# A change to a kernel

A Trainium2 kernel in raw Bass. Each change is traced through the code before it is run; then its result is given, and at the end why.

## The inputs

From the reference program:

~~~python
D_MODEL = 1024
BATCH = 1
SEQ = 256
DEPTH = 1
N_MEM = 256
HEAD_DIM = 64
FOX_HEADS = D_MODEL // HEAD_DIM
FOX_W = FOX_HEADS * HEAD_DIM
SB_HEADS = D_MODEL // HEAD_DIM
SB_W = SB_HEADS * HEAD_DIM
LRU_W = D_MODEL
LRU_BLOCKS = D_MODEL // HEAD_DIM
LRU_BW = LRU_W // LRU_BLOCKS
LRU_CONV = 4
LRU_C = 8.0
MEM_HEADS = 4
MEM_HD = D_MODEL // MEM_HEADS
MEM_W = MEM_HEADS * MEM_HD
N_BRANCH = 4
BRANCH_W = D_MODEL
D_FF = ((8 * D_MODEL // 3 + 255) // 256) * 256
FFN_CONV = 3
Q_BLOCK = 128
EPS = 1e-6
N_IN = 3 * FOX_W + FOX_HEADS + 2 * LRU_W + 3 * SB_W + MEM_W + N_BRANCH * D_MODEL
DEPTH_2 = 2
GRID_W = 64
CTX_LEN = 256
N_HEADS = 8
N_KV_HEADS = 2
HEAD_DIM_2 = 128
Q_PER_KV = N_HEADS // N_KV_HEADS
ROPE_THETA = 10000.0
GLA_HEADS = 4
GLA_DK = D_MODEL // 2 // GLA_HEADS
GLA_DV = D_MODEL // GLA_HEADS
GLA_RANK = 16
GLA_TAU = 16.0
GLA_CHUNK = 64
CONV_CH = D_MODEL
CONV_WIDTH = 31
D_FF_2 = -(-8 * D_MODEL // (3 * 256)) * 256
ALPHA = (2.0 * DEPTH_2) ** 0.25
def setup_inputs(seed=0):
    out = dict(first_inputs(seed))
    for name, value in second_inputs(seed + 1).items():
        if name != "x":
            out[name + "_2"] = value
    return out
def setup_inputs(seed=0):
    import zlib
    import numpy as np
    out = dict(_drawn_inputs(seed))
    spreads = {}
    factors = {'attn_norm_g': 6.676,
     'mem_norm_g': 8.0,
     'fox_q_norm_g': 8.0,
     'fox_k_norm_g': 8.0,
     'lru_conv_b': 5.65,
     'lru_b_a': 8.0,
     'lru_b_x': 8.0,
     'mem_q_norm_g': 8.0,
     'mem_k_norm_g': 8.0,
     'b_gate': 8.0,
     'ffn_norm_g': 4.93,
     'ffn_conv_b': 8.0,
     'ctx_2': 8.0,
     'c_ctx_2': 8.0,
     'b_ada_2': 6.706,
     'q_norm_2': 8.0,
     'k_norm_2': 8.0,
     'w_att_o_2': 7.4,
     'gla_w_a2_2': 8.0,
     'gla_b_a_2': 8.0,
     'gla_norm_2': 8.0,
     'conv_b_dw_2': 8.0,
     'conv_ln_g_2': 8.0,
     'conv_ln_b_2': 8.0}
    for name, (base, spread) in spreads.items():
        noise = np.random.default_rng([zlib.crc32(name.encode()), seed]).standard_normal(out[name].shape)
        drawn = base * np.exp(spread * noise) if base else spread * noise
        out[name] = jnp.asarray(drawn.astype(out[name].dtype))
    for name, factor in factors.items():
        out[name] = (out[name] * factor).astype(out[name].dtype)
    return out
~~~

## The kernel

This version passes the check below. Parts that the changes do not touch are left out, as marked.

~~~python
from contextlib import ExitStack
import numpy as np
import concourse.bass as bass
from concourse import mybir
F32 = mybir.dt.float32
BF16 = mybir.dt.bfloat16
U32 = mybir.dt.uint32
ALU = mybir.AluOpType
ACT = mybir.ActivationFunctionType
AX = mybir.AxisListType.X
P = 128
D = 1024
KC = D // P
S = 256
T2 = 2 * S
CTX = slice(0, S)
XS = slice(S, T2)
# ... lines 18 to 20 left out
EPS = 1e-6
# ... lines 22 to 24 left out
FW = 112
# ... lines 26 to 29 left out
ACT_SET_SIGMOID = 2
ACT_SET_LN_EXP = 6
# ... lines 32 to 35 left out
def first_column(layer):
    return 0 if layer < LAYERS - 1 else S
def norm_column(kind, layer):
    return 0 if kind == "ln_mixer" else first_column(layer)
def phases():
    full = KC * P
    out = [("prepare", 0, 1, []), ("forget", 0, 1, []),
           ("fox_first", 0, 1, [full] * 3), ("fox", 0, 7, [full] * 3), ("fox_last", 0, 1, []),
           ("lru_in", 0, 8, [full, full, 2 * P]),
           ("stick_first", 0, 1, [full] * 3), ("stick", 0, 7, [full] * 3), ("stick_last", 0, 1, []),
           ("memory_first", 0, 1, [full] * 6), ("memory", 0, 3, [full] * 6), ("memory_last", 0, 1, []),
           ("merge1", 0, 8, [full] * 8), ("out1", 0, 2, [full] * 4),
           ("norm_ffn1", 0, 1, []), ("up1", 0, 11, [full] * 4),
           ("down1", 0, 4, [full, full, 6 * P] * 2)]
    for l in range(LAYERS):
        out += [("ln_mixer", l, 1, []),
                ("attend_first", l, 1, [full] * 4), ("attend", l, 1, [full] * 6), ("attend_last", l, 1, [full] * 2),
# ... lines 53 to 55 left out
                ("ln_ffn", l, 1, []), ("up2", l, 11, [full] * 4),
                ("down2", l, 4, [full, full, 6 * P] * 2), ("post_ffn", l, 1, [])]
    return out
def column_layout(names_widths):
    at, out = 0, {}
    for name, width in names_widths:
# ... lines 62 to 75 stand in the diff
          ("strict_big", 3 * P), ("levels", len(LEVELS) * P), ("twice_ident", P), ("cos", S), ("sin", S),
          ("run_f", T2), ("run_b", T2)]
CCOL, N_CONSTS = column_layout(CONSTS)
EARLY_CONSTS = CCOL["mean128"]
# ... lines 80 to 84 left out
    def sem(self, name):
        if name not in self.sems:
            self.sems[name] = self.ctx.enter_context(self.nc.semaphore(name))
        return self.sems[name]
class Step:
    def __init__(self, tally, plan, number, turn):
        self.tally, self.plan, self.number, self.turn = tally, plan, number, turn
        self.made = {}
        self.layer = plan[number][1]
        kind = plan[number][0]
# ... lines 95 to 97 left out
        self.next = 0 if kind.endswith("_first") else turn + 1
# ... lines 99 to 104 left out
    def done(self, name, k=0):
        return self.tally.sem(name), (self.start(name) + (k + 1)) * self.unit(name)
    def before(self, name, k=0):
# ... lines 108 to 116 left out
    def tick(self, name):
        self.made[name] = self.made.get(name, 0) + 1
        row = self.tally.seen.setdefault(name, {})
        row[self.number] = row.get(self.number, 0) + 1
        return self.tally.sem(name), self.unit(name)
def program(nc, params, consts, stream, ada, cond, x_in, mem_in, ctx_in, out, counted):
    plan = phases()
    with ExitStack() as ctx:
        tally = Tally(nc, ctx, counted)
        def sb(name, *shape):
            return ctx.enter_context(nc.sbuf_tensor(name, [P, *shape], F32))
        X = sb("X", KC, T2)
        H = sb("H", KC, T2)
        YG = sb("YG", 3 * KC * T2)
        MX = sb("MX", KC, T2)
        SQ = sb("SQ", KC, T2)
        WORK = sb("WORK", 6144)
        PR = sb("PR", N_PARAMS)
        CN = sb("CN", N_CONSTS)
        slots = sb("W", SLOTS, KC, P)
        W = [slots[:, u] for u in range(SLOTS)]
        small = sb("small", 64)
        MODS = [sb(f"MOD{l}", ADA_TILES, 2) for l in range(LAYERS)]
        ada_sums = sb("ada_sums", ADA_MERGE, 2)
        tile_sum = sb("tile_sum", T2)
        lru_c = sb("lru_c", KC)
        bank = [ctx.enter_context(nc.psum_tensor(f"bank{b}", [P, 512], F32)) for b in range(8)]
# ... lines 144 to 148 left out
        def const(name, width=P, rows=P, at=0):
            return CN[0:rows, CCOL[name] + at:CCOL[name] + at + width]
        def par(name, c=0, rows=P):
            return PR[0:rows, bass.ds(PCOL[name] + c, 1)]
        def work(at, *shape):
            n = int(np.prod(shape))
            v = WORK[:, at:at + n]
            if len(shape) == 2:
                v = v.rearrange("p (a b) -> p a b", a=shape[0])
            return v
        def wide(ap, n):
            return ap.broadcast_to([ap.shape[0], ap.shape[1], n])
        ident = const("ident")
# ... lines 162 to 167 left out
        rstd = work(4096, 2, 512)
        vt = work(5120, 4, P)
        kn2 = work(2560, 2, S)
        forget_f = sb("forget_f", S)
        ident_b = ctx.enter_context(nc.sbuf_tensor("ident_b", [P, P], BF16))
        causal_b = ctx.enter_context(nc.sbuf_tensor("causal_b", [P, P], BF16))
# ... lines 174 to 177 left out
        block = ctx.enter_context(nc.Block())
        def run(engine, bodies, prologue=None, ahead=(), heads=None):
# ... lines 180 to 193 stand in the diff
                        body(Step(tally, plan, number, 0))
                    else:
                        with engine.Fori(0, turns) as turn:
                            body(Step(tally, plan, number, turn))
                engine.drain().then_inc(tally.sem("phase_done"), 1)
        def soft_max(dve, s, k, logits, segments):
            dve.wait_ge(*s.done("logits", k))
            for j, (o, w) in enumerate(segments):
                mm = dve.tensor_reduce(rowmax[:, k % 2, j:j + 1], logits[:, o:o + w], AX, ALU.max, negate=True)
            mm.then_inc(*s.tick("rowmax"))
        def soft_exp(act, s, k, logits, segments):
            act.wait_ge(*s.done("rowmax", k))
            act.wait_ge(*s.before(f"transposed{k % 2}", k // 2))
            for j, (o, w) in enumerate(segments):
                e = act.activation(probs[:, k % 2, o:o + w], logits[:, o:o + w], ACT.Exp,
                                   bias=rowmax[:, k % 2, j:j + 1], accum_out=rowsum[:, k % 2, j:j + 1])
# ... lines 210 to 247 left out
        def attend_order(s):
            heads = attend_projections(s)
# ... lines 250 to 325 left out
        up_s = work(0, 2, T2)
        up_c = work(1024, 2, T2)
# ... lines 328 to 337 stand in the diff
                if not n:
                    continue
                s = Step(tally, plan, number, 0)
                for u, w in enumerate(widths):
                    slot = u % SLOTS
                    if last_use[slot]:
                        sp.wait_ge(tally.sem("unit"), last_use[slot])
                    sp.dma_start(W[slot][:, 0:w // P, :], stream[first + u, :, 0:w]
# ... lines 346 to 351 stand in the diff
                if turns > 1:
                    with sp.Fori(1, turns) as turn:
                        for u, w in enumerate(widths):
                            sp.wait_ge(tally.sem("unit"), turn * n + (first - n + u + 1))
                            sp.dma_start(W[u][:, 0:w // P, :], stream[turn * n + (first + u), :, 0:w]
# ... lines 357 to 360 left out
            sp.wait_ge(tally.sem("phase_done"), WORKERS * len(plan))
            sp.dma_start(out, X[:, :, XS]).then_inc(tally.sem("stored"), 16)
            sp.wait_ge(tally.sem("stored"), 16)
        @block.tensor
        def _(pe):
            follows = [("ln_ffn", 0), ("ln_ffn", 1), ("ln_mixer", 1)]
# ... lines 367 to 374 left out
            def project_tokens(s, u, outs, col0, tick=True):
                pe.wait_ge(*s.done(f"loaded{u}"))
                for t, o in enumerate(outs):
                    for c in range(KC):
                        m = pe.matmul(o, H[:, c, col0 + t * P:col0 + (t + 1) * P], W[u][:, c, :],
# ... lines 380 to 383 left out
            def mean_square(s, out_ap, cols, name):
                for c in range(KC):
                    pe.wait_ge(*s.done("squared", c))
# ... lines 387 to 397 stand in the diff
                o = [bank[7][64 * k:64 * k + 64, 0:S] for k in range(2)]
                for k in range(2):
# ... lines 400 to 412 left out
            def fox(s):
# ... lines 414 to 429 left out
                if s.projects:
                    pe.wait_ge(*s.before("rstd"))
# ... lines 432 to 435 left out
                    m.then_inc(*s.tick("variance"))
# ... lines 437 to 441 left out
            def lru_in(s):
# ... lines 443 to 452 left out
            def stick(s):
                if s.attends:
# ... lines 455 to 457 left out
                    rows = [slice(64 * k, 64 * k + 64) for k in range(2)]
# ... lines 459 to 524 left out
            def merge1(s):
# ... lines 526 to 566 left out
            def layernorm(s):
                c0 = norm_column(s.plan[s.number][0], s.layer)
                kind = s.plan[s.number][0]
                if kind in ("conv_norm", "post_mixer", "post_ffn"):
                    m = pe.matmul(bank[0][:, 0:T2 - c0], const("mean1024"), tile_sum[:, c0:T2], start=True, stop=True)
# ... lines 572 to 588 left out
            def attend(s):
# ... lines 590 to 592 left out
                for stage, i, part, parts in attend_order(s):
# ... lines 594 to 633 left out
                    elif stage == "logits":
                        g, kind, q = units[i]
# ... lines 636 to 662 left out
            def gla(s):
# ... lines 664 to 753 left out
                m.then_inc(*s.tick("variance"))
            def conv(s):
                cols = slice(first_column(s.layer), T2)
# ... lines 757 to 760 left out
                for b in range(2):
                    pe.wait_ge(*s.before(f"gate{b}"))
                    project(s, 2 + 2 * b, bank[2 + 2 * b][:, 0:n], cols)
                    pe.wait_ge(*s.before(f"mixed{b}"))
                    project(s, 3 + 2 * b, bank[3 + 2 * b][:, 0:n], cols, src=Y2[b])
            run(pe, {"prepare": prepare, "forget": forget, "fox": fox, "lru_in": lru_in,
                     "stick": stick,
                     "memory": memory, "merge1": merge1, "out1": out_tiles, "norm_ffn1": norm_ffn1, "up1": up,
                     "down1": down, "ln_mixer": layernorm, "attend": attend,
# ... lines 770 to 777 stand in the diff
                act.add_instruction(mybir.InstLoadActFuncSet(
                    act_func_set_id=which, name=nc.get_next_instruction_name(),
                    engine=mybir.EngineType.Activation, ins=[], outs=[]))
            def fence(s):
                act.wait_ge(*s.so_far("act"))
            def rsqrt(s, out_ap, mean_ap, tmp, factor=1.0, name="rstd", eps=EPS):
                act.activation(tmp, mean_ap, ACT.Ln, bias=eps).then_inc(*s.tick("act"))
                fence(s)
# ... lines 786 to 793 stand in the diff
                act.activation(y, bank[7][0:FW, 0:S], ACT.Identity, bias=par("bf", 0, FW)).then_inc(*s.tick("act"))
                fence(s)
                act.activation(e, y, ACT.Abs).then_inc(*s.tick("act"))
                fence(s)
# ... lines 798 to 807 stand in the diff
                    act.wait_ge(*s.before("variance"))
                act.activation(sq2[:, j, 0:width], bank[j][:, 0:width], ACT.Square).then_inc(*s.tick("qk_squared"))
            def rstd_pair(s, factors, readers):
                act.wait_ge(*s.done("variance"))
                act.wait_ge(*s.before(readers))
                act.activation(rstd[:, 1, :], bank[3][:, :], ACT.Ln, bias=EPS).then_inc(*s.tick("act"))
                fence(s)
                for j, factor in enumerate(factors):
                    e = act.activation(rstd[:, 0, j * S:(j + 1) * S], rstd[:, 1, j * S:(j + 1) * S], ACT.Exp,
                                       scale=-0.5, bias=float(np.log(factor)))
                e.then_inc(*s.tick("rstd"))
# ... lines 819 to 825 left out
            def fox(s):
# ... lines 827 to 833 left out
                    soft_take(act, s, 0, bank[6], 3 * P)
                    soft_take(act, s, 1, bank[5], 3 * P)
# ... lines 836 to 843 stand in the diff
                act.activation(lru_r[:, bass.ds(i * S, S)], bank[2][:, 0:S], ACT.Sigmoid, bias=par("lru_ba", i))
                act.activation(lru_i[:, bass.ds(i * S, S)], bank[3][:, 0:S], ACT.Sigmoid, bias=par("lru_bx", i))\
# ... lines 846 to 848 left out
                act.activation(lru_t2[:, cs], lru_t2[:, cs], ACT.Tanh, scale=float(np.sqrt(2 / np.pi)))
                act.wait_ge(*s.done("log_a"))
                act.activation(lru_t1[:, cs], lru_r[:, cs], ACT.Tanh)
            def lru_root(s):
                cs = bass.ds(s.next * S, S)
                act.wait_ge(*s.done("one_minus_a2"))
                act.activation(lru_u, lru_u, ACT.Ln).then_inc(*s.tick("act"))
                fence(s)
                act.activation(lru_u, lru_u, ACT.Exp, scale=0.5)
                act.activation(lru_r[:, cs], lru_r[:, cs], ACT.Exp).then_inc(*s.tick("root"))
            def stick(s):
                if s.attends:
                    for k in range(2):
# ... lines 862 to 866 left out
                        act.activation(e, bank[4 + k][:, 0:3 * P], ACT.Abs).then_inc(*s.tick("log_beta"))
                        act.wait_ge(*s.so_far("log_beta"))
                        act.activation(e, e, ACT.Exp, scale=-1.0).then_inc(*s.tick("act"))
                        fence(s)
                        act.activation(e, e, ACT.Ln, bias=1.0).then_inc(*s.tick("log1p"))
# ... lines 872 to 900 left out
            def merge(s, count, width, bias):
                for n in range(count):
                    act.wait_ge(*s.done("unit", 2 * n))
                    act.wait_ge(*s.before(f"mixed{n}"))
                    act.activation(sg[:, n, 0:width], bank[2 * n][:, 0:width], ACT.Sigmoid,
                                   bias=bias(n)).then_inc(*s.tick(f"gate{n}"))
            def merge1(s):
                merge(s, 4, S, lambda n: par("b_gate", s.turn + n * KC))
            def norm_ffn1(s):
                for c in range(KC):
                    act.activation(SQ[:, c, XS], X[:, c, XS], ACT.Square).then_inc(*s.tick("squared"))
                act.wait_ge(*s.done("variance"))
                rsqrt(s, work(0, S), bank[0][:, 0:S], work(512, S))
            def up1(s):
# ... lines 915 to 917 left out
            def up2(s):
                n = T2 - first_column(s.layer)
                for j in range(2):
# ... lines 921 to 927 stand in the diff
                c0 = norm_column(s.plan[s.number][0], s.layer)
                n = T2 - c0
                conv = s.plan[s.number][0] == "conv_norm"
                cen = Y2[2] if conv else H
                for c in range(KC):
                    act.wait_ge(*s.done("centred", c))
                    act.activation(SQ[:, c, c0:T2], cen[:, c, c0:T2], ACT.Square).then_inc(*s.tick("squared"))
                act.wait_ge(*s.done("variance"))
                rsqrt(s, work(0, n), bank[1][:, 0:n], work(512, n))
                if conv:
                    tables(ACT_SET_SIGMOID)
                for c in range(KC):
                    act.wait_ge(*s.done("scaled", c))
                    for part in ([0, 1] if c0 == 0 else [1]):
                        cs = slice(part * S, (part + 1) * S)
                        act.activation(dest[:, c, cs], cen[:, c, cs], ACT.Identity, scale=scale(c, part),
                                       bias=shift(c, part)).then_inc(*s.tick("affine"))
                    if conv:
                        act.wait_ge(*s.so_far("affine"))
                        act.activation(SQ[:, c, c0:T2], cen[:, c, c0:T2], ACT.Sigmoid).then_inc(*s.tick("conv_sig"))
# ... lines 948 to 963 left out
            def attend(s):
                heads, units = attend_projections(s), attend_units(s.layer)
                normed = [f for f, head in enumerate(heads) if head != "v"]
                for stage, i, part, parts in attend_order(s):
                    if stage == "project" and part == parts - 1:
# ... lines 969 to 972 left out
                        else:
                            n = T2 if heads[i] == "k" else T2 - first_column(s.layer)
                            act.wait_ge(*s.before("variance", normed.index(i)))
                            act.activation(sq2[:, 0, 0:n], attend_bank(s, i)[:, 0:n], ACT.Square)\
                               .then_inc(*s.tick("head_squared"))
                    elif stage == "variance":
                        n = T2 if heads[i] == "k" else T2 - first_column(s.layer)
                        act.wait_ge(*s.done("variance", normed.index(i)))
# ... lines 981 to 990 left out
            def gla(s):
# ... lines 992 to 1000 left out
                for func, scale, bias in ((ACT.Abs, 1.0, 0.0), (ACT.Exp, -1.0, 0.0), (ACT.Ln, 1.0, 1.0)):
                    fence(s)
                    for d in range(2):
                        e = (gtmp, gtmp2)[d]
                        act.activation(e, dist[:, d, :] if func == ACT.Abs else e, func, scale=scale, bias=bias)\
                           .then_inc(*s.tick("gate_ln" if func == ACT.Ln else "act"))
                act.wait_ge(*s.done("unit", 2))
                act.activation(gq[:, c0:T2], bank[0][:, 0:n], ACT.Copy, scale=P ** -0.5).then_inc(*s.tick("q_taken"))
# ... lines 1009 to 1022 left out
                act.activation(kw[:, :, :], kw[:, :, :], ACT.Exp, scale=1 / GLA_TAU).then_inc(*s.tick("kw_exp"))
# ... lines 1024 to 1045 left out
                for u in range(2):
                    act.wait_ge(*s.done("unit", 5 + u))
                    act.activation(gr[:, u, 0:n], bank[6 + u][:, 0:n], ACT.Exp, scale=-1.0).then_inc(*s.tick("r_exp"))
                act.wait_ge(*s.done("gla_out"))
                for e in range(2):
                    act.activation(dist[:, e, 0:n], bank[6 + e][:, 0:n], ACT.Square).then_inc(*s.tick("gla_squared"))
                act.wait_ge(*s.done("variance"))
                rsqrt(s, eq[:, 0:n], bank[0][:, 0:n], ek[:, 0:n], 1.0, "gla_rstd")
            def conv(s):
                n = T2 - first_column(s.layer)
                act.wait_ge(*s.done("unit", 1))
                act.wait_ge(*s.before("glu"))
                act.activation(conv_sg[:, 0:n], bank[1][:, 0:n], ACT.Sigmoid).then_inc(*s.tick("glu_sig"))
                for b in range(2):
                    act.wait_ge(*s.done("unit", 2 + 2 * b))
                    act.wait_ge(*s.before(f"mixed{b}"))
                    act.activation(sg2[:, b, 0:n], bank[2 + 2 * b][:, 0:n], ACT.Sigmoid).then_inc(*s.tick(f"gate{b}"))
            bodies = {"prepare": prepare, "forget": forget, "fox": fox, "lru_in": lru_in,
                      "stick": stick, "memory": memory, "merge1": merge1, "norm_ffn1": norm_ffn1, "up1": up1,
                      "ln_mixer": ln_mixer, "attend": attend, "gla": gla,
                      "conv": conv, "conv_norm": conv_norm, "post_mixer": post_mixer, "ln_ffn": ln_ffn,
                      "up2": up2, "post_ffn": post_ffn}
            sets = {"prepare": ACT_SET_LN_EXP, "lru_in": ACT_SET_SIGMOID, "stick_first": ACT_SET_LN_EXP,
                    "merge1": ACT_SET_SIGMOID,
# ... lines 1070 to 1109 stand in the diff
                link(s, dve.reciprocal(t, t))
                link(s, dve.tensor_tensor(t, t, e, ALU.mult))
                link(s, dve.tensor_tensor(w, t, t, ALU.mult))
                link(s, dve.tensor_scalar(q, w, 2.0 / 19, 2.0 / 17, ALU.mult, ALU.add))
                for n in range(15, 0, -2):
                    link(s, dve.tensor_tensor(q, q, w, ALU.mult))
                    link(s, dve.tensor_scalar(q, q, 2.0 / n, None, ALU.add))
                link(s, dve.tensor_tensor(q, q, t, ALU.mult))
                lam = PR[:, PCOL["lru_lam"]:PCOL["lru_lam"] + KC]
# ... lines 1119 to 1126 stand in the diff
                r = slice(64 * k, 64 * k + 64)
                dve.tensor_copy(y[r, s.now, :], bank[7][r, 0:S]).then_inc(*s.tick(f"taken_out{k}"))
            def fox(s):
# ... lines 1130 to 1134 left out
                if s.projects:
# ... lines 1136 to 1141 left out
                    dve.wait_ge(*s.done("rstd"))
                    for k, rows in enumerate((slice(0, 64), slice(64, P))):
                        o = dve.scalar_tensor_tensor(qn2[rows, k, :], bank[0][rows, 0:S], PR[rows, PCOL["fox_qg"]:PCOL["fox_qg"] + 1],
                                                     rstd[rows, 0, 0:S], ALU.mult, ALU.mult)
                    o.then_inc(*s.tick("q_taken"))
                    for k, rows in enumerate((slice(0, 64), slice(64, P))):
                        o = dve.scalar_tensor_tensor(kn2[rows, k, :], bank[1][rows, 0:S], PR[rows, PCOL["fox_kg"]:PCOL["fox_kg"] + 1],
                                                     rstd[rows, 0, S:T2], ALU.mult, ALU.mult)
# ... lines 1150 to 1153 left out
            def lru_in(s):
# ... lines 1155 to 1157 left out
                link(s, dve.tensor_scalar(xc, bank[0][:, 0:S], par("lru_w", i + 3 * KC), par("lru_b", i),
                                          ALU.mult, ALU.add))
# ... lines 1160 to 1162 left out
                    o = dve.scalar_tensor_tensor(part, bank[0][:, 0:S - sh], par("lru_w", i + tap * KC), part,
                                                 ALU.mult, ALU.add)
# ... lines 1165 to 1192 left out
            def stick(s):
                if s.projects:
                    lru_square(s)
                if s.attends:
                    for k in range(2):
# ... lines 1198 to 1200 left out
                        dve.tensor_tensor(e, e, const("strict", 3 * P), ALU.mult).then_inc(*s.tick("softplus"))
# ... lines 1202 to 1218 left out
            def memory(s):
# ... lines 1220 to 1225 left out
                if s.projects:
                    dve.wait_ge(*s.done("rstd"))
                    for u in range(2):
                        o = dve.scalar_tensor_tensor(kn[:, u * S:(u + 1) * S], bank[0][:, u * S:(u + 1) * S],
                                                     par("mem_kg", u), rstd[:, 0, 0:S], ALU.mult, ALU.mult)
                    o.then_inc(*s.tick("k_taken"))
                    for u in range(2):
# ... lines 1233 to 1239 stand in the diff
                u = k % ADA_SLOTS
                dve.wait_ge(tally.sem("ada_done"), n + (k + 1))
# ... lines 1242 to 1251 left out
            def merge(s, count, cols):
                w = T2 - cols.start
                for n in range(count):
                    dve.wait_ge(*s.done("unit", 2 * n + 1))
                    dve.wait_ge(*s.done(f"gate{n}"))
                    dest = MX[:, s.turn, cols]
# ... lines 1258 to 1260 left out
                    else:
                        link(s, dve.tensor_tensor(sg[:, n, 0:w], sg[:, n, 0:w], bank[2 * n + 1][:, 0:w], ALU.mult))
                        dve.tensor_tensor(dest, dest, sg[:, n, 0:w], ALU.add).then_inc(*s.tick(f"mixed{n}"))
# ... lines 1264 to 1267 left out
            def merge1(s):
                merge(s, 4, XS)
            def merge2(s):
                c0 = first_column(s.layer)
                for j in range(2):
# ... lines 1273 to 1276 left out
                    dve.tensor_tensor(MX[:, tile, c0:T2], MX[:, tile, c0:T2], g, ALU.add)\
                       .then_inc(*s.tick(f"mixed{j}"))
            def out1(s):
                for u in range(4):
# ... lines 1281 to 1287 stand in the diff
                ada_keep(n, 1, n - ADA_TILES, 2, 8 + 11 + 1)
            def down1(s):
                n = s.turn * ADA_DOWN + (ADA_TILES + ADA_UP * 11 + 2)
                for j in range(2):
                    dve.wait_ge(*s.done("unit", 3 * j + 2))
                    t = X[:, s.turn * 2 + j, XS]
                    dve.tensor_tensor(t, t, bank[j][:, 0:S], ALU.add).then_inc(*s.tick(f"added{j}"))
# ... lines 1295 to 1319 left out
            def norm_ffn1(s):
                dve.wait_ge(*s.done("rstd"))
# ... lines 1322 to 1324 left out
            def up1(s):
                for j in range(2):
# ... lines 1327 to 1334 left out
                    dve.scalar_tensor_tensor(c[:, 2:S], g[:, 0:S - 2], par("ffn_w", f), c[:, 2:S],
                                             ALU.mult, ALU.add).then_inc(*s.tick(f"gate_conv{j}"))
# ... lines 1337 to 1343 left out
            def up2(s):
# ... lines 1345 to 1361 left out
            def layernorm(s):
                c0 = norm_column(s.plan[s.number][0], s.layer)
                n = T2 - c0
                kind = s.plan[s.number][0]
                src, cen = (Y2[2], Y2[2]) if kind == "conv_norm" else (X, H)
# ... lines 1367 to 1383 left out
            def attend(s):
                c0 = first_column(s.layer)
                cos, sin = const("cos", S), const("sin", S)
                heads, units = attend_projections(s), attend_units(s.layer)
                normed = [f for f, head in enumerate(heads) if head != "v"]
                for stage, i, part, parts in attend_order(s):
                    if stage in ("variance", "rotate"):
                        n = T2 if heads[i] == "k" else T2 - c0
                        dest = att_ks[s.next % 2] if heads[i] == "k" else att_q[:, heads[i], c0:T2]
                    if stage == "variance":
                        gain = par(f"kg{s.layer}" if heads[i] == "k" else f"qg{s.layer}")
# ... lines 1395 to 1413 left out
                    elif stage == "values":
                        g, kind, q = units[i]
# ... lines 1416 to 1515 left out
            def conv(s):
# ... lines 1517 to 1527 left out
                for tap in range(CONV):
                    src, w = padded[:, parts, tap:tap + S], par(f"conv_w{s.layer}", s.turn + tap * KC)
# ... lines 1530 to 1541 left out
                link(s, dve.tensor_tensor(total, total, sums[0], ALU.add))
                for b in range(2):
                    dve.wait_ge(*s.done("unit", 3 + 2 * b))
                    dve.wait_ge(*s.done(f"gate{b}"))
                    dest, gates = MX[:, s.turn, c0:T2], sg2[:, b, 0:n]
                    if b == 0:
                        dve.tensor_tensor(dest, gates, bank[3][:, 0:n], ALU.mult).then_inc(*s.tick("mixed0"))
                        dve.wait_ge(*s.done("mixed0"))
                    else:
                        link(s, dve.tensor_tensor(gates, gates, bank[5][:, 0:n], ALU.mult))
                        dve.tensor_tensor(dest, dest, gates, ALU.add).then_inc(*s.tick("mixed1"))
            run(dve, {"prepare": prepare, "forget": forget, "fox": fox, "lru_in": lru_in,
                      "stick": stick, "memory": memory, "merge1": merge1, "out1": out1, "norm_ffn1": norm_ffn1,
                      "up1": up1, "down1": down1, "ln_mixer": layernorm,
# ... lines 1556 to 1562 stand in the diff
                pool.nop().then_inc(tally.sem(name), 1)
            number = {kind: n for n, (kind, layer, _, _) in reversed(list(enumerate(plan)))}
            pool.wait_ge(tally.sem("phase_done"), WORKERS * number["memory_first"])
            pool.dma_start(MX[:, :, CTX], cond).then_inc(tally.sem("cond_loaded"), 16)
            pool.wait_ge(tally.sem("phase_done"), WORKERS * number["merge1"])
# ... lines 1568 to 1575 left out
def unit(w, col, width=P):
    rows = w.shape[0]
# ... lines 1578 to 1633 left out
def parameters(a):
# ... lines 1635 to 1639 left out
    wf = np.zeros((P, KC, FW), np.float32)
    bf = np.zeros((FW, 1), np.float32)
# ... lines 1642 to 1646 left out
    put("fox_qg", np.tile(a["fox_q_norm_g"][0], 2)[:, None])
    put("fox_kg", np.tile(a["fox_k_norm_g"][0], 2)[:, None])
# ... lines 1649 to 1665 left out
def constants():
# ... lines 1667 to 1701 left out
    rows = np.arange(P)[:, None] % 64
# ... lines 1703 to 1709 left out
def kernel(**inputs):
# ... lines 1711 to 1718 left out
    def build(counted):
        nc = bacc.Bacc("TRN2", target_bir_lowering=False, num_devices=1)
        ins = {k: nc.dram_tensor(k, v.shape, F32, kind="ExternalInput").ap() for k, v in arrays.items()}
# ... lines 1722 to 1729 left out
~~~

## The check

Each version is built for the chip and then run in the instruction-level simulator with its race detector on. The run must end, and the outputs must be finite and agree with the reference within bounds. A version can fail by a data race, a semaphore race, a deadlock, NaN or inf, wrong values, a read of memory that it has not written, or a refusal by the build. The simulator fills memory that was never written with NaN and refuses most reads of bytes that still belong to an earlier tile.

## Change 1, to the kernel above

~~~diff
--- before.py
+++ after.py
@@ -62,14 +62,16 @@
         out[name] = at
         at += width
     return out, at
-PARAMS = [("attn_g", KC), ("mem_g", KC), ("wf", KC * FW), ("bf", 1), ("fox_qg", 1), ("fox_kg", 1),
-          ("lru_w", 4 * KC), ("lru_b", KC), ("lru_ba", KC), ("lru_bx", KC), ("lru_lam", KC),
+PARAMS = [("lru_lam", KC), ("attn_g", KC), ("wf", KC * FW), ("bf", 1), ("fox_qg", 1), ("fox_kg", 1),
+          ("mem_g", KC),
+          ("lru_w", 4 * KC), ("lru_b", KC), ("lru_ba", KC), ("lru_bx", KC),
           ("mem_qg", 2), ("mem_kg", 2), ("b_gate", 4 * KC), ("ffn_g", KC), ("ffn_w", 3 * FT), ("ffn_b", FT)]
 for _l in range(LAYERS):
     PARAMS += [(f"b_ada{_l}", 48), (f"qg{_l}", 1), (f"kg{_l}", 1), (f"wglr{_l}", KC * 48), (f"gla_ba{_l}", 8),
                (f"gla_g{_l}", 2), (f"conv_w{_l}", CONV * KC), (f"conv_b{_l}", KC), (f"conv_g{_l}", KC),
                (f"conv_be{_l}", KC), (f"ln1_g{_l}", KC), (f"ln1_b{_l}", KC), (f"ln2_g{_l}", KC), (f"ln2_b{_l}", KC)]
 PCOL, N_PARAMS = column_layout(PARAMS)
+EARLY_PARAMS = PCOL["mem_g"]
 CONSTS = [("ident", P), ("mean1024", P), ("mean64", P), ("causal_neg", P), ("head_mul", 16), ("head_add", 16),
           ("keys_mul", 1), ("keys_add", 1),
           ("mean128", P), ("mean256", P), ("ones", P), ("suffix", P), ("swap", P), ("strict", 3 * P),
@@ -180,14 +182,14 @@
             for number, (kind, layer, turns, _) in enumerate(plan):
                 if number and (kind, layer) not in ahead:
                     engine.wait_ge(tally.sem("phase_done"), WORKERS * number)
-                if kind == "stick_first":
-                    engine.wait_ge(tally.sem("late_inputs"), 32)
+                if kind == "lru_in":
+                    engine.wait_ge(tally.sem("late_inputs"), 48)
                 if kind == "stick":
                     engine.wait_ge(tally.sem("strict_cast"), 1)
                 if prologue is not None:
                     prologue(kind)
                 if heads is not None and kind in heads:
-                    heads[kind]()
+                    heads[kind](layer)
                 body = bodies.get(kind.removesuffix("_first").removesuffix("_last"))
                 if body is not None:
                     if turns == 1:
@@ -328,10 +330,12 @@
         small_f = work(0, 2, S)
         @block.sync
         def _(sp):
-            sp.dma_start(X[:, :, XS], x_in).then_inc(tally.sem("inputs"), 16)
-            sp.dma_start(MX[:, :, CTX], mem_in).then_inc(tally.sem("inputs"), 16)
-            sp.dma_start(CN[:, 0:EARLY_CONSTS], consts[:, 0:EARLY_CONSTS]).then_inc(tally.sem("inputs"), 16)
-            sp.dma_start(PR[:, :], params).then_inc(tally.sem("inputs"), 16)
+            lam = slice(PCOL["lru_lam"], PCOL["lru_lam"] + KC)
+            sp.dma_start(PR[:, lam], params[:, lam]).then_inc(tally.sem("lam_loaded"), 16)
+            for h in range(2):
+                sp.dma_start(X[:, 4 * h:4 * h + 4, XS], x_in[:, 4 * h:4 * h + 4, :]).then_inc(tally.sem(f"x_loaded{h}"), 16)
+            sp.dma_start(CN[:, 0:EARLY_CONSTS], consts[:, 0:EARLY_CONSTS]).then_inc(tally.sem("consts_loaded"), 16)
+            sp.dma_start(PR[:, KC:EARLY_PARAMS], params[:, KC:EARLY_PARAMS]).then_inc(tally.sem("params_loaded"), 16)
             first, last_use = 0, [0] * SLOTS
             for number, (kind, layer, turns, widths) in enumerate(plan):
                 n = len(widths)
@@ -346,6 +350,9 @@
                                  .rearrange("p (c m) -> p c m", m=P)).then_inc(*s.tick(f"loaded{slot}"))
                     last_use[slot] = first + u + 1
                 if kind == "fox":
+                    sp.dma_start(MX[:, :, CTX], mem_in).then_inc(tally.sem("mem_loaded"), 16)
+                    sp.dma_start(PR[:, EARLY_PARAMS:N_PARAMS], params[:, EARLY_PARAMS:N_PARAMS])\
+                      .then_inc(tally.sem("late_inputs"), 16)
                     sp.dma_start(X[:, :, CTX], ctx_in).then_inc(tally.sem("late_inputs"), 16)
                     sp.dma_start(CN[:, EARLY_CONSTS:N_CONSTS], consts[:, EARLY_CONSTS:N_CONSTS])\
                       .then_inc(tally.sem("late_inputs"), 16)
@@ -387,11 +394,19 @@
                     m = pe.matmul(out_ap, const("mean1024"), SQ[:, c, cols], start=c == 0, stop=c == KC - 1)
                 m.then_inc(*s.tick(name))
             def prepare(s):
-                pe.wait_ge(tally.sem("inputs"), 64)
-                mean_square(s, bank[0][:, :], slice(0, T2), "variance")
+                pe.wait_ge(tally.sem("consts_loaded"), 16)
+                mean_square(s, bank[0][:, 0:S], XS, "variance")
+                pe.wait_ge(tally.sem("params_loaded"), 16)
+                forget(s)
+            def mem_variance(layer):
+                pe.wait_ge(tally.sem("mem_squared"), KC)
+                for c in range(KC):
+                    m = pe.matmul(bank[3][:, 0:S], const("mean1024"), SQ[:, c, CTX], start=c == 0, stop=c == KC - 1)
+                m.then_inc(tally.sem("mem_variance"), 1)
             def forget(s):
                 wf = PR[:, PCOL["wf"]:PCOL["wf"] + KC * FW].rearrange("p (c m) -> p c m", c=KC)
                 for c in range(KC):
+                    pe.wait_ge(*s.done("attn_normed", c))
                     m = pe.matmul(bank[7][0:FW, 0:S], wf[:, c, :], H[:, c, XS], start=c == 0, stop=c == KC - 1)
                 m.then_inc(*s.tick("forget_logits"))
             def pv_pair(s, values, weights):
@@ -770,8 +785,8 @@
                      "gla": gla, "conv": conv, "conv_norm": layernorm, "merge2": merge2,
                      "out2": out_tiles,
                      "post_mixer": layernorm, "ln_ffn": layernorm, "up2": up, "down2": down, "post_ffn": layernorm},
-                ahead=[("fox_first", 0), ("up1", 0), ("attend_first", 0), ("attend_first", 1), ("up2", 0), ("up2", 1)]
-                + follows)
+                ahead=[("forget", 0), ("fox_first", 0), ("up1", 0), ("attend_first", 0), ("attend_first", 1), ("up2", 0), ("up2", 1)]
+                + follows, heads={"fox_last": mem_variance})
         @block.scalar
         def _(act):
             def tables(which):
@@ -786,8 +801,25 @@
                 act.activation(out_ap, tmp, ACT.Exp, scale=-0.5, bias=float(np.log(factor)))\
                    .then_inc(*s.tick(name))
             def prepare(s):
+                act.wait_ge(tally.sem("lam_loaded"), 16)
+                lam = PR[:, PCOL["lru_lam"]:PCOL["lru_lam"] + KC]
+                act.activation(small[:, 0:KC], lam, ACT.Abs).then_inc(*s.tick("act"))
+                fence(s)
+                act.activation(small[:, 0:KC], small[:, 0:KC], ACT.Exp, scale=-1.0).then_inc(*s.tick("lam_exp"))
+                for c in range(KC):
+                    act.wait_ge(tally.sem(f"x_loaded{c // 4}"), 16)
+                    act.activation(SQ[:, c, XS], X[:, c, XS], ACT.Square).then_inc(*s.tick("squared"))
                 act.wait_ge(*s.done("variance"))
-                rsqrt(s, work(1024, T2), bank[0][:, :], work(1536, T2))
+                rsqrt(s, work(1024, S), bank[0][:, 0:S], work(1536, S))
+                forget(s)
+            def square_mem(c):
+                act.wait_ge(tally.sem("mem_loaded"), 16)
+                act.activation(SQ[:, c, CTX], MX[:, c, CTX], ACT.Square).then_inc(tally.sem("mem_squared"), 1)
+            def mem_rstd(layer):
+                act.wait_ge(tally.sem("mem_variance"), 1)
+                act.activation(tile_sum[:, CTX], bank[3][:, 0:S], ACT.Ln, bias=EPS).then_inc(tally.sem("mem_rstd"), 1)
+                act.wait_ge(tally.sem("mem_rstd"), 1)
+                act.activation(tile_sum[:, CTX], tile_sum[:, CTX], ACT.Exp, scale=-0.5).then_inc(tally.sem("mem_rstd"), 1)
             def forget(s):
                 act.wait_ge(*s.done("forget_logits"))
                 y, e = small_f[0:FW, 0, :], small_f[0:FW, 1, :]
@@ -798,10 +830,6 @@
                 act.activation(e, e, ACT.Exp, scale=-1.0).then_inc(*s.tick("act"))
                 fence(s)
                 act.activation(e, e, ACT.Ln, bias=1.0).then_inc(*s.tick("forget_ln"))
-                lam = PR[:, PCOL["lru_lam"]:PCOL["lru_lam"] + KC]
-                act.activation(small[:, 0:KC], lam, ACT.Abs).then_inc(*s.tick("act"))
-                fence(s)
-                act.activation(small[:, 0:KC], small[:, 0:KC], ACT.Exp, scale=-1.0).then_inc(*s.tick("lam_exp"))
             def square_pair(s, j, unit_event, width):
                 act.wait_ge(*s.done("unit", unit_event))
                 if j == 0:
@@ -836,8 +864,10 @@
                 if s.projects:
                     rstd_pair(s, (64 ** -0.5, 1.0), "k_taken")
                     take_values(s)
+                    square_mem(s.next)
             def lru_in(s):
                 i = s.turn
+                act.wait_ge(tally.sem("mem_normed"), 1)
                 act.wait_ge(*s.done("unit", 1))
                 act.activation(lru_g[:, bass.ds(i * S, S)], bank[1][:, 0:S], ACT.Copy).then_inc(*s.tick("gate_taken"))
                 act.wait_ge(*s.done("unit", 2))
@@ -921,7 +951,7 @@
                     act.wait_ge(*s.done("unit", 2 * j))
                     act.wait_ge(*s.before(f"hidden{j}"))
                     act.activation(up_s[:, j, 0:n], bank[2 * j][:, 0:n], ACT.Sigmoid).then_inc(*s.tick(f"gate_sig{j}"))
-            def condition():
+            def condition(layer):
                 act.wait_ge(tally.sem("cond_loaded"), 16)
                 act.activation(cond_sig, MX[:, :, CTX], ACT.Sigmoid).then_inc(tally.sem("cond_sig"), 1)
             def layernorm(s, dest, scale, shift):
@@ -1070,40 +1100,17 @@
                     "norm_ffn1": ACT_SET_LN_EXP, "up1": ACT_SET_SIGMOID, "ln_mixer": ACT_SET_LN_EXP,
                     "conv": ACT_SET_SIGMOID, "conv_norm": ACT_SET_LN_EXP, "post_mixer": ACT_SET_LN_EXP,
                     "up2": ACT_SET_SIGMOID, "post_ffn": ACT_SET_LN_EXP}
-            run(act, bodies, lambda kind: tables(sets[kind]) if kind in sets else None, heads={"merge1": condition})
+            run(act, bodies, lambda kind: tables(sets[kind]) if kind in sets else None, heads={"fox_last": mem_rstd, "merge1": condition})
         @block.vector
         def _(dve):
             def link(s, instruction):
                 instruction.then_inc(*s.tick("dve"))
                 dve.wait_ge(*s.so_far("dve"))
-            def rms_apply(s, dest, src, gain, r):
-                for c in range(KC):
-                    dve.scalar_tensor_tensor(dest[:, c, :], src[:, c, :], par(gain, c), r, ALU.mult, ALU.mult)
             def prepare(s):
-                dve.memset(tile_sum[:, :], 0.0)
-                dve.wait_ge(tally.sem("inputs"), 64)
-                for c in range(KC):
-                    dve.tensor_tensor(SQ[:, c, CTX], MX[:, c, CTX], MX[:, c, CTX], ALU.mult)
-                    dve.tensor_tensor(SQ[:, c, XS], X[:, c, XS], X[:, c, XS], ALU.mult).then_inc(*s.tick("squared"))
-                dve.wait_ge(*s.done("rstd"))
-                rms_apply(s, H[:, :, XS], X[:, :, XS], "attn_g", work(1024, T2)[:, XS])
-            def forget(s):
-                rms_apply(s, H[:, :, CTX], MX[:, :, CTX], "mem_g", work(1024, T2)[:, CTX])
-                y, e = small_f[0:FW, 0, :], small_f[0:FW, 1, :]
-                dve.tensor_copy(ident_b[:, :], ident)
-                dve.tensor_copy(causal_b[:, :], const("causal_neg"))
                 dve.memset(qn2[64:P, 0, :], 0.0)
                 dve.memset(qn2[0:64, 1, :], 0.0)
                 dve.memset(kn2[64:P, 0, :], 0.0)
                 dve.memset(kn2[0:64, 1, :], 0.0)
-                dve.wait_ge(*s.done("forget_ln"))
-                link(s, dve.scalar_tensor_tensor(e, y, 0.0, e, ALU.min, ALU.subtract))
-                link(s, dve.memset(y, 1.0))
-                link(s, dve.tensor_tensor_scan(forget_f[0:FW, :], y, e, 0.0, ALU.mult, ALU.add))
-                for k, rows in enumerate((slice(64, FW), slice(0, FW - 64))):
-                    o = dve.tensor_scalar(kn2[rows, k, :], forget_f[rows, :], CN[rows, CCOL["keys_mul"]:CCOL["keys_mul"] + 1],
-                                          CN[rows, CCOL["keys_add"]:CCOL["keys_add"] + 1], ALU.mult, ALU.add)
-                link(s, o)
                 dve.wait_ge(*s.done("lam_exp"))
                 e, t, w, q = (small[:, j * KC:(j + 1) * KC] for j in range(4))
                 link(s, dve.tensor_scalar(t, e, 2.0, None, ALU.add))
@@ -1119,8 +1126,34 @@
                 link(s, dve.tensor_scalar(t, lam, -1.0, 0.0, ALU.mult, ALU.max))
                 link(s, dve.tensor_tensor(q, q, t, ALU.add))
                 dve.tensor_scalar(lru_c[:, :], q, -8.0, None, ALU.mult)
-            def cast_strict():
-                dve.wait_ge(tally.sem("late_inputs"), 32)
+                dve.wait_ge(tally.sem("consts_loaded"), 16)
+                dve.tensor_copy(ident_b[:, :], ident)
+                dve.tensor_copy(causal_b[:, :], const("causal_neg"))
+                dve.wait_ge(tally.sem("params_loaded"), 16)
+                dve.wait_ge(*s.done("rstd"))
+                for c in range(KC):
+                    dve.scalar_tensor_tensor(H[:, c, XS], X[:, c, XS], par("attn_g", c), work(1024, S), ALU.mult, ALU.mult)\
+                       .then_inc(*s.tick("attn_normed"))
+                forget(s)
+            def norm_mem(layer):
+                dve.wait_ge(tally.sem("mem_rstd"), 2)
+                for c in range(KC):
+                    o = dve.scalar_tensor_tensor(H[:, c, CTX], MX[:, c, CTX], par("mem_g", c), tile_sum[:, CTX],
+                                                 ALU.mult, ALU.mult)
+                o.then_inc(tally.sem("mem_normed"), 1)
+                dve.wait_ge(tally.sem("mem_normed"), 1)
+                dve.memset(tile_sum[:, :], 0.0)
+            def forget(s):
+                y, e = small_f[0:FW, 0, :], small_f[0:FW, 1, :]
+                dve.wait_ge(*s.done("forget_ln"))
+                link(s, dve.scalar_tensor_tensor(e, y, 0.0, e, ALU.min, ALU.subtract))
+                link(s, dve.memset(y, 1.0))
+                link(s, dve.tensor_tensor_scan(forget_f[0:FW, :], y, e, 0.0, ALU.mult, ALU.add))
+                for k, rows in enumerate((slice(64, FW), slice(0, FW - 64))):
+                    o = dve.tensor_scalar(kn2[rows, k, :], forget_f[rows, :], CN[rows, CCOL["keys_mul"]:CCOL["keys_mul"] + 1],
+                                          CN[rows, CCOL["keys_add"]:CCOL["keys_add"] + 1], ALU.mult, ALU.add)
+                link(s, o)
+            def cast_strict(layer):
                 dve.tensor_copy(strict_b[:, :], const("strict_big", 3 * P)).then_inc(tally.sem("strict_cast"), 1)
             def take_pair(s, k, y):
                 dve.wait_ge(*s.done(f"pv{k}"))
@@ -1233,7 +1266,7 @@
                         o = dve.scalar_tensor_tensor(qn[:, u * S:(u + 1) * S], bank[1][:, u * S:(u + 1) * S],
                                                      par("mem_qg", u), rstd[:, 0, S:T2], ALU.mult, ALU.mult)
                     o.then_inc(*s.tick("q_taken"))
-            def condition():
+            def condition(layer):
                 dve.wait_ge(tally.sem("cond_sig"), 1)
                 dve.tensor_tensor(MX[:, :, CTX], MX[:, :, CTX], cond_sig, ALU.mult).then_inc(tally.sem("ada_done"), 1)
             def ada_tile(n, k):
@@ -1281,7 +1314,7 @@
                     dve.wait_ge(*s.done("unit", u))
                     t = X[:, s.turn * 4 + u, XS]
                     dve.tensor_tensor(t, t, bank[u][:, 0:S], ALU.add).then_inc(*s.tick(f"added{u}"))
-            def ada_before_down1():
+            def ada_before_down1(layer):
                 n = ADA_TILES + ADA_UP * 11
                 for k in range(2):
                     ada_tile(n, k)
@@ -1556,7 +1589,7 @@
                       "attend": attend, "gla": gla, "conv": conv, "conv_norm": layernorm, "merge2": merge2,
                       "out2": out2, "post_mixer": layernorm, "ln_ffn": layernorm, "up2": up2, "down2": down2,
                       "post_ffn": layernorm},
-                heads={"stick_first": cast_strict, "merge1": condition, "down1": ada_before_down1})
+                heads={"lru_in": norm_mem, "stick_first": cast_strict, "merge1": condition, "down1": ada_before_down1})
         @block.gpsimd
         def _(pool):
             for name in sorted(tally.primed):
~~~

### Trace

1. Hunks, in order.
   - PARAMS is reordered (`lru_lam` first, `mem_g` after `fox_kg`) and `EARLY_PARAMS` is added.
   - `run`: the `late_inputs` wait moves to `lru_in` at 48, and heads get `layer`.
   - SP start: `lam_loaded`, `x_loaded0/1`, `consts_loaded`, `params_loaded`. SP at `fox`: `mem_loaded` and a third `late_inputs` DMA.
   - PE: `prepare` does XS only and calls `forget(s)`; `mem_variance` uses bank 3; `forget` gains an `attn_normed` wait; `("forget", 0)` joins `ahead`.
   - ACT: `prepare` takes the lam work, the squares and `forget(s)`; `square_mem` and `mem_rstd` are new; `lru_in` waits `mem_normed`.
   - DVE: `prepare` takes lam, casts, norm and `forget(s)`; `norm_mem` is new and zeroes `tile_sum`; `cast_strict` loses its wait; the heads change.

2. Parameter columns. `lru_lam` occupies 0 to 7, since KC = 8. `PR[:, KC:EARLY_PARAMS]` then covers attn_g, wf, bf, fox_qg and fox_kg, and the late DMA covers mem_g to the end. All columns are loaded once with no overlap. `fox_qg` and `fox_kg`, read in fox, lie in the early part. The first late reads are `mem_g` in the `lru_in` head and `lru_w`, both behind `late_inputs` 48 = 3 × 16.

3. Startup loads. ACT waits `lam_loaded` before Abs and `x_loaded{c // 4}` before each square: c = 0 and 3 use half 0, c = 4 and 7 use half 1. PE waits `consts_loaded` before `mean1024`, then `params_loaded` before `wf`. DVE reads `lam` after `lam_exp`, which follows ACT's `lam_loaded` wait, and reads X after `rstd`, which follows variance, squares and both X loads. Each DMA has its own semaphore and is waited at its full 16. Those reads are ordered.

4. Can `prepare` itself finish? ACT ticks `squared` 8 times, PE produces `variance` in bank 0, ACT ticks `rstd`, and DVE ticks `attn_normed` 8 times:
   `dve.scalar_tensor_tensor(H[:, c, XS], ...).then_inc(*s.tick("attn_normed"))`.
   PE's inner `forget(s)` has `pe.wait_ge(*s.done("attn_normed", c))`. In phase 0 the start is 0, so c = 0 waits for 1, c = 4 for 5 and c = 7 for 8. It then ticks `forget_logits`, ACT goes on to `forget_ln`, and DVE finishes the scan. DVE's own lam wait comes before anything that depends on PE, so there is no cycle. Phase 0 completes on all engines.

5. Is the old `forget` phase gone, now that `prepare` calls it? `phases()` prints `("prepare", 0, 1, []), ("forget", 0, 1, [])`, and no hunk touches that line. The body tables are also outside the hunks: `run(pe, {"prepare": prepare, "forget": forget, ...`, the ACT `bodies = {"prepare": prepare, "forget": forget, ...`, and `run(dve, {"prepare": prepare, "forget": forget, ...`. So phase 1 looks up `forget` and runs `body(Step(tally, plan, number, 0))` with number 1 on all three engines. `forget` is executed a second time.

6. What does the second run wait for on PE? `done` returns `(self.start(name) + (k + 1)) * self.unit(name)`. The body of `start` is left out. `tick` records counts per phase in `row[self.number]`, and a done event of a later phase must lie beyond the earlier phases' ticks. With 8 ticks recorded in phase 0, `start("attn_normed")` in phase 1 is 8, so c = 0 waits for 9.

7. Who could make the ninth increment? The only printed tick of `attn_normed` is in DVE `prepare`. The DVE `forget` now begins with `dve.wait_ge(*s.done("forget_ln"))` and has no normalisation loop. `prepare` is phase 0 with one turn. The total stays 8, so PE stops at the first wait of phase 1.

8. Do the others free it? In phase 1 ACT waits `phase_done` for phase 0, which is reached, then `forget_logits` at its second value, which PE would tick only after its matmuls. DVE waits for the second `forget_ln`, which ACT would tick later. PE waits on `attn_normed` 9. Listing `("forget", 0)` in `ahead` only skips PE's `phase_done` wait; it does not skip the body. SP can prefetch weights but then waits for `unit` and at the end for `phase_done`. No printed instruction on another queue increments `attn_normed`. The machine stands still.

9. Could a race be reported before that point? In phase 0 the DVE memsets of `qn2` and `kn2` touch WORK columns 2560 upward for `kn2`, away from `small_f` (0 to 511) and `work(1024, S)` and `work(1536, S)`. Bank 0 goes from PE to ACT behind `variance`, and bank 7 behind `forget_logits`. ACT overwrites `small[:, 0:KC]` with a fence between. DVE's chain on `small` is linked. ACT's `small_f` writes precede DVE's use through `forget_ln`. Nothing unordered shows.

10. The remaining places, if execution got there. `square_mem(s.next)` runs for 0 in fox_first and 1 to 7 in fox, giving `mem_squared` = 8 = KC. In fox_first it waits `mem_loaded`, whose DMA SP issues after fox's first three loads. Those need units from fox_first, and square_mem comes after `take_values`, so no cycle is visible there. `mem_variance` writes bank 3 after the `phase_done` wait of fox_last, behind the last Ln of `rstd_pair`.

11. `mem_rstd` goes from 1 to 2 on one engine with a wait between, and DVE waits for 2. `norm_mem` waits `mem_normed` before the memset of `tile_sum`. `cast_strict` may drop its wait, because DVE waited 48 at `lru_in`. Whether scratch views share SQ's CTX half during fox stands in left-out lines. About ten semaphores are added against the 256 on the core, of which some are reserved; the total cannot be formed.

12. Weighing. The duplicate `forget` in phase 1 is met on every schedule, very early, and before the memory-norm hunks. An unseen piece is `start`; a count of earlier phases' ticks is the reading that `done` and `tick` support. The forecast is that PE will wait for a ninth `attn_normed` that is never made, and the run will hang.

Verdict before the run: it deadlocks (chance of passing: 6 in 100).

### Result

The version deadlocked.

~~~text
DeadlockException: Deadlock detected!
simulate(): machine quiescent with 46 timeline(s) still parked — deadlock:
  core 0 I-10624: parked on SemWait { wait: SyncWait { sync_type: semaphore, id: 116, ant_name: Some("phase_done"), wait_mode: sem_ge_imm, wait_value: Some(27), wait_reg: None }, receive_overhead_ns: 8 }
  core 0 I-1382: parked on SemWait { wait: SyncWait { sync_type: semaphore, id: 120, ant_name: Some("attn_normed"), wait_mode: sem_ge_imm, wait_value: Some(9), wait_reg: None }, receive_overhead_ns: 29 }
  core 0 I-4973: parked on SemWait { wait: SyncWait { sync_type: semaphore, id: 121, ant_name: Some("forget_logits"), wait_mode: sem_ge_imm, wait_value: Some(2), wait_reg: None }, receive_overhead_ns: 8 }
[cut]
~~~

## Trying a fix

Steps 5 to 7 found it: the message's `attn_normed` wait for 9 is PE's phase-1 `forget`, and `forget_logits` 2 is ACT's. The duplicate plan entry must go. Merely emptying that phase would let PE, listed in `ahead`, count twice into `phase_done` before DVE finishes `prepare`.

~~~diff
--- before.py
+++ after.py
@@ -40,5 +40,5 @@
 def phases():
     full = KC * P
-    out = [("prepare", 0, 1, []), ("forget", 0, 1, []),
+    out = [("prepare", 0, 1, []),
            ("fox_first", 0, 1, [full] * 3), ("fox", 0, 7, [full] * 3), ("fox_last", 0, 1, []),
            ("lru_in", 0, 8, [full, full, 2 * P]),
@@ -786,5 +786,5 @@
                      "out2": out_tiles,
                      "post_mixer": layernorm, "ln_ffn": layernorm, "up2": up, "down2": down, "post_ffn": layernorm},
-                ahead=[("forget", 0), ("fox_first", 0), ("up1", 0), ("attend_first", 0), ("attend_first", 1), ("up2", 0), ("up2", 1)]
+                ahead=[("fox_first", 0), ("up1", 0), ("attend_first", 0), ("attend_first", 1), ("up2", 0), ("up2", 1)]
                 + follows, heads={"fox_last": mem_variance})
         @block.scalar
~~~

With one `forget` run, `attn_normed` needs only its eight increments, and every `phase_done` target follows the shorter plan. PE may enter `fox_first` early, but its variance needs squares that ACT makes only after all workers finish `prepare`. The likely remaining risk is a left-out scratch view sharing SQ's CTX half during fox, or a left-out use of the removed phase's position. The printed ordering makes a pass the more probable result. Chance of passing: 80 in 100.

The patched version passed the check.

The run confirms that one `forget` suffices and that no second fault shows under the check; the patched version was not run on a chip. The patch cures the fault; of the change it gives up only the `("forget", 0)` entry in `ahead`, whose phase no longer exists. The `"forget"` keys left in the body tables are inert. That PE's `fox_first` variance waits for ACT's squares rests on left-out lines, though the forecast states it flatly. The warning about an emptied phase was not tested.

## Why change 1 failed

The deciding rule is that a wait for at least a count can pass only if the instructions that run supply that many increments; it comes from the code and the message. Before the change `forget` ran only as its own phase, and its PE body had no `attn_normed` wait. A chip would stop as well: the Trainium skill's page on debugging hangs lists an unsatisfiable set of semaphore waits as a cause.

The trace in hindsight. The forecast was right, and steps 5 to 7 decided it. The printed wait value settles the doubt about the left-out body of `start`, on which step 6 rested, and ACT's parked wait confirms step 8. Step 10's remark on bank 3 and step 11's open question about SQ's CTX half rested partly on left-out lines; the patched version, which keeps those lines, passed the check.

To carry over. When a phase's body is moved into another phase, check whether the old entry in the phase list still runs it and whether that second run is meant. For each wait added to the moved body, check that its producer makes enough ticks for every phase that still runs it.
